# A change to a kernel

A Trainium2 kernel in raw Bass. Each change is traced through the code before it is run; then its result is given, and at the end why.

## The inputs

From the reference program:

~~~python
D_MODEL = 1024
BATCH = 1
SEQ = 256
DEPTH = 2
CHUNK = 64
N_MIXERS = 2
POOL_WINDOWS = (2, 4, 8, 16)
N_POOL_GROUPS = len(POOL_WINDOWS)
POOL_GROUP_DIM = D_MODEL // N_POOL_GROUPS
HEAD_DIM = 64
N_HEADS = D_MODEL // HEAD_DIM
Q_BLOCK = 128
D_FF_DENSE = ((8 * D_MODEL // 3 + 127) // 128) * 128
N_EXPERTS = 8
TOP_K = 2
D_FF_EXPERT = 7 * D_MODEL // 2
RMS_EPS = 1e-6
N_POOL_LAYERS = (DEPTH + 1) // 2
N_ATTN_LAYERS = DEPTH // 2
N_DENSE_LAYERS = (DEPTH + 1) // 2
N_MOE_LAYERS = DEPTH // 2
NEG_INF = -1e30
kernel_name = "hybrid_pool_fox_moe_trunk"
_drawn_inputs = setup_inputs
def setup_inputs(seed: int = 0) -> dict:
    key = jax.random.key(seed)
    ks = jax.random.split(key, 16)
    D, H = D_MODEL, N_HEADS
    def nrm(k, shape, fan_in):
        return jax.random.normal(k, shape, jnp.float32) * (fan_in ** -0.5)
    x = jax.random.normal(ks[0], (BATCH, SEQ, D), jnp.float32)
    norm_g = 1.0 + 0.05 * jax.random.normal(ks[1], (DEPTH, 4, D), jnp.float32)
    pool_w = nrm(ks[2], (N_POOL_LAYERS, N_POOL_GROUPS, POOL_GROUP_DIM, POOL_GROUP_DIM), POOL_GROUP_DIM)
    pool_scale = 1.0 + 0.1 * jax.random.normal(ks[3], (N_POOL_LAYERS, D), jnp.float32)
    attn_w_in = nrm(ks[4], (N_ATTN_LAYERS, D, 3 * D + H), D)
    attn_b_f = 3.0 + 0.5 * jax.random.normal(ks[5], (N_ATTN_LAYERS, H), jnp.float32)
    attn_w_out = nrm(ks[6], (N_ATTN_LAYERS, D, D), D)
    ffn_w_gate = nrm(ks[7], (N_DENSE_LAYERS, D, D_FF_DENSE), D)
    ffn_w_up = nrm(ks[8], (N_DENSE_LAYERS, D, D_FF_DENSE), D)
    ffn_w_down = nrm(ks[9], (N_DENSE_LAYERS, D_FF_DENSE, D), D_FF_DENSE)
    moe_w_router = nrm(ks[10], (N_MOE_LAYERS, D, N_EXPERTS), D)
    moe_w_gate = nrm(ks[11], (N_MOE_LAYERS, N_EXPERTS, D, D_FF_EXPERT), D)
    moe_w_up = nrm(ks[12], (N_MOE_LAYERS, N_EXPERTS, D, D_FF_EXPERT), D)
    moe_w_down = nrm(ks[13], (N_MOE_LAYERS, N_EXPERTS, D_FF_EXPERT, D), D_FF_EXPERT)
    return {"x": x, "norm_g": norm_g, "pool_w": pool_w, "pool_scale": pool_scale,
            "attn_w_in": attn_w_in, "attn_b_f": attn_b_f, "attn_w_out": attn_w_out,
            "ffn_w_gate": ffn_w_gate, "ffn_w_up": ffn_w_up, "ffn_w_down": ffn_w_down,
            "moe_w_router": moe_w_router, "moe_w_gate": moe_w_gate,
            "moe_w_up": moe_w_up, "moe_w_down": moe_w_down}
def setup_inputs(seed=0):
    import zlib
    import numpy as np
    out = dict(_drawn_inputs(seed))
    spreads = {}
    factors = {}
    for name, (base, spread) in spreads.items():
        noise = np.random.default_rng([zlib.crc32(name.encode()), seed]).standard_normal(out[name].shape)
        drawn = base * np.exp(spread * noise) if base else spread * noise
        out[name] = __import__('jax').numpy.asarray(drawn.astype(out[name].dtype))
    for name, factor in factors.items():
        out[name] = (out[name] * factor).astype(out[name].dtype)
    return out
~~~

## The kernel

This version passes the check below. Parts that the changes do not touch are left out, as marked.

~~~python
from contextlib import ExitStack, nullcontext
import numpy as np
import concourse.bass as bass
from concourse import mybir
P = 128
D = 1024
KB = D // P
T = 256
TB = T // P
HALF = 512
POOL_WINDOWS = (2, 4, 8, 16)
POOL_G = len(POOL_WINDOWS)
H = 16
HD = D // H
# ... lines 15 to 20 left out
E = 8
# ... lines 22 to 25 left out
UNIT = 2048
RAW_SLOTS = 10
EXTRA_SLOTS = 5
# ... lines 29 to 31 left out
QK_U0 = V_U0 + 4
# ... lines 33 to 35 left out
PAIRS = E // 2
# ... lines 37 to 45 left out
LAST_YG = 10
# ... lines 47 to 60 left out
    for tb in range(TB):
        for i, to in enumerate((sel, sel2)):
# ... lines 63 to 65 left out
    for tb in range(TB):
# ... lines 67 to 74 left out
    for tb in range(TB):
# ... lines 76 to 83 left out
def is_pair(p, n):
    return isinstance(p, int) and p == n
# ... lines 86 to 89 left out
def trunk(nc, x_d, norm_g, pool_w, pool_scale, w_in, b_f, w_out, ffn_gate, ffn_up, ffn_down,
# ... lines 91 to 98 left out
    with ExitStack() as ctx:
        def sb(name, shape, dt=f32):
            return ctx.enter_context(nc.sbuf_tensor(name, shape, dt))
        def sem(name):
            return ctx.enter_context(nc.semaphore(name))
        with nc.sbuf_tensor("order", [P, 8], f32) as order, nc.sbuf_tensor("order_i", [P, 8], u32) as order_i:
            pass
# ... lines 106 to 108 left out
        root_t = sb("root_t", [P, 8, TB])
        rstd = sb("rstd", [P, 8, TB])
        gain_t6 = sb("gain_t6", [P, KB])
        bf = sb("bf", [H, 1])
        with nc.sbuf_tensor("raw_lo", [P, RAW_SLOTS, UNIT], f32r) as raw_lo:
            pass
        raw = sb("raw", [P, RAW_SLOTS, UNIT])
        w_hi = sb("w_hi", [P, SPLIT_SLOTS, UNIT], f32r)
        x = sb("x", [P, TB, D])
        xn = sb("xn", [P, TB, D])
        with nc.sbuf_tensor("x_t", [P, KB, T], f32) as x_t:
# ... lines 120 to 133 stand in the diff
        with nc.sbuf_tensor("gain", [P, 2, D], f32) as gain:
            pass
        h_b = sb("h_b", [P, KB, CAP_B])
        aT_b = sb("aT_b", [P, HALF])
        gain_last = sb("gain_last", [P, D])
# ... lines 139 to 141 left out
        with nc.sbuf_tensor("aT_b2", [P, HALF], f32) as aT_b2:
            pass
        aT_hi = sb("aT_hi", [P, HALF], f32r)
        aT_lo = sb("aT_lo", [P, HALF], f32r)
        with nc.sbuf_tensor("small_w", [P, KB, H + E], f32) as small_w:
            pass
# ... lines 148 to 152 left out
        with nc.sbuf_tensor("bands", [P, POOL_G, 3 * P], f32) as bands, \
                nc.sbuf_tensor("scale", [P, D], f32) as scale:
            pass
        with ExitStack() as attn:
            def sa(name, shape, dt=f32):
                return attn.enter_context(nc.sbuf_tensor(name, shape, dt))
            with nc.sbuf_tensor("w_hi_q", [P, UNIT], f32r) as w_hi_q:
                pass
            qk = sa("qk", [P, 2 * T])
# ... lines 162 to 172 left out
            with nc.sbuf_tensor("w_hi_h", [P, UNIT], f32r) as w_hi_h:
                pass
            head_row = sa("head_row", [LO_ROW + H, H, P], f32r)
            with nc.sbuf_tensor("silu_w", [P, HALF], f32) as silu_w, nc.sbuf_tensor("act_w", [P, HALF], f32) as act_w, \
                    nc.sbuf_tensor("aT_hi_w", [P, HALF], f32r) as aT_hi_w, \
                    nc.sbuf_tensor("aT_lo_w", [P, HALF], f32r) as aT_lo_w:
                pass
            with nc.sbuf_tensor("h_whole", [P, KB, T], f32) as h_whole:
                pass
            o_lo = sa("o_lo", [P, KB, T], f32r)
            with nc.sbuf_tensor("norm_rows", [KB, P], f32) as norm_rows, nc.sbuf_tensor("ident8", [KB, KB], f32) as ident8:
                pass
            with nc.sbuf_tensor("w_hi_v", [P, UNIT], f32r) as w_hi_v:
# ... lines 186 to 213 left out
        with nc.sbuf_tensor("raw_extra_lo", [P, EXTRA_SLOTS - 1, UNIT], f32r) as raw_extra_lo:
            pass
        raw_extra = sb("raw_extra", [P, EXTRA_SLOTS - 1, UNIT])
        bank = [ctx.enter_context(nc.psum_tensor(f"bank{i}", [P, HALF], f32)) for i in range(8)]
# ... lines 218 to 223 left out
        def last_out(tb, half):
            return bank[(3, 5, 6, 7)[2 * tb + half]][:, :]
# ... lines 226 to 228 left out
        unit_used = sem("unit_used")
# ... lines 230 to 253 left out
        sqrt_done = sem("sqrt_done")
        gain_in = [sem("gain_in0"), sem("gain_in1")]
        out_in = sem("out_in")
        sq_done = sem("sq_done")
# ... lines 258 to 264 left out
        yg_done = sem("yg_done")
        x_done = sem("x_done")
# ... lines 267 to 271 left out
        small_hi = sem("small_hi")
        small_lo = sem("small_lo")
        f_psum = sem("f_psum")
        fz_done = sem("fz_done")
        fe_done = sem("fe_done")
# ... lines 277 to 282 stand in the diff
        mx_done = sem("mx_done")
        exp_done = sem("exp_done")
        p_done = sem("p_done")
        pT_psum = sem("pT_psum")
# ... lines 287 to 306 left out
        he_hi_done = sem("he_hi_done")
        he_lo_done = sem("he_lo_done")
        ye_act = sem("ye_act")
        ye_dve = sem("ye_dve")
# ... lines 311 to 316 stand in the diff
        landed, on_slot = [], [0] * RAW_SLOTS
        for u in range(MOE_U0):
            on_slot[u % RAW_SLOTS] += 32 if QK_U0 <= u < OUT_U0 else 16
            landed.append(on_slot[u % RAW_SLOTS])
# ... lines 321 to 394 left out
        def sq_at(n, tb):
            if n == 0:
                return tb + 1
            if n == 7:
                return 20 + 2 * tb + 2
            before, pre = 2 + 6 * ((n - 1) // 2), n % 2 == 0
            if n < 3 or n > 4:
                return before + (4 + tb + 1 if pre else 2 * tb + 2)
            return before + 3 * tb + (3 if pre else 2)
# ... lines 404 to 414 left out
            return tb_of(b) + 1 if phase == 1 else 2 + 4 * (phase - 2) + b + 1
        def tb_of(b):
            return b // 2
        def input_bank(phase, b):
# ... lines 419 to 424 stand in the diff
            def rows(w, first, blocks, col, n):
                return w[first * P:(first + blocks) * P, col:col + n].rearrange("(b p) n -> p b n", p=P)
            def row_pairs(w, first):
                return w[first * P:(first + 2) * P, :].rearrange("(p b) n -> p (b n)", b=2)[:, None, :]
            def load(u, src, n):
                if u >= RAW_SLOTS:
                    sp.wait_ge(unit_used, u - RAW_SLOTS + 1)
                sp.dma_start(part(raw, u % RAW_SLOTS, n), src).then_inc(raw_in[u % RAW_SLOTS], 16)
            for tb in range(TB):
                sp.dma_start(x[:, tb, :], x_d[0, tb * P:(tb + 1) * P, :]).then_inc(x_in[tb], 16)
            sp.dma_start(bands[:, :, :], bands_d).then_inc(bands_in, 16)
            load(0, pool_w[0].rearrange("g (b p) n -> p (g b) n", p=P), FG)
            sp.dma_start(scale[:, :], pool_scale.to_broadcast([P, D])).then_inc(scale_in, 16)
            sp.dma_start(gain[:, 1, :], norm_g[0, 1:2, :].to_broadcast([P, D])).then_inc(pool_gain_in, 16)
            sp.dma_start(consts[:, :], consts_d).then_inc(consts_in, 16)
            sp.dma_start(gain_t[:, :], norm_g[0, 2, :].rearrange("(k p) -> p k", p=P),
# ... lines 441 to 443 left out
            sp.dma_start(small_w[:, :, 0:H],
                         w_in[0, :, 3 * D:3 * D + H].rearrange("(k p) n -> p k n", p=P)).then_inc(small_in, 16)
# ... lines 446 to 449 left out
            sp.dma_start(bf[:, :], b_f.rearrange("o h -> h o")).then_inc(small_in, 16)
# ... lines 451 to 461 left out
            for j in range(H // 2):
                u = QK_U0 + j
                sp.wait_ge(unit_used, u - RAW_SLOTS + 1)
                for i in range(2):
                    sp.dma_start(part(raw, u % RAW_SLOTS, T)[:, :, i * P:(i + 1) * P],
                                 rows(w_in[0], 0, KB, i * D + j * P, P)).then_inc(raw_in[u % RAW_SLOTS], 16)
# ... lines 468 to 471 left out
            def raw_free(p, j):
                pair, at = divmod(j, PAIR_UNITS)
                if at < ROUND_UNITS:
                    sp.wait_ge(unit_used, p * ROUND_UNITS + (pair * ROUND_UNITS + MOE_U0 + at + 1))
                else:
                    sp.wait_ge(b_used, p * (2 * ROUND_UNITS) + (pair * 2 * ROUND_UNITS + used_b(0, at)))
            def load_e(p, j, src, n):
# ... lines 479 to 481 left out
                elif EXPERT_RING[j] < RAW_SLOTS:
                    sp.wait_ge(unit_used, MOE_U0 - RAW_SLOTS + EXPERT_RING[j] + 1)
                else:
                    sp.wait_ge(*[(unit_used, OUT_U0), (unit_used, OUT_U0 + 1), (unit_used, MOE_U0), (x_done, 6),
                                 (x_done, 6)][EXPERT_RING[j] - RAW_SLOTS])
                sp.dma_start(blocks_of(raw_slot(s), n), src).then_inc(raw_in[s], 16)
            def expert_a(p, e, ahead=0):
                at = ahead * 2 * ROUND_UNITS
                gate_e, up_e, down_e = matrix(moe_gate, e), matrix(moe_up, e), matrix(moe_down, e)
                for s in range(-1, N_BG):
# ... lines 492 to 501 left out
                    if s >= 0 and halves_a(s) == 2:
                        for u in range(2):
                            load_e(p, at + j_down(s, 1) + u, row_pairs(down_e, KB * s + 4 + 2 * u), UNIT)
            def expert_b(p, e):
                gate_e, up_e, down_e = matrix(moe_gate, e), matrix(moe_up, e), matrix(moe_down, e)
                for s in range(-1, N_BG):
                    if s < N_BG - 1:
                        n, blocks = b_cols(s + 1), KB // units_b(s + 1)
                        for u in range(units_b(s + 1)):
                            load_e(p, j_gate_b(s + 1) + u, rows(gate_e, blocks * u, blocks, (s + 1) * D, n), n)
                        for u in range(units_b(s + 1)):
                            load_e(p, j_up_b(s + 1) + u, rows(up_e, blocks * u, blocks, (s + 1) * D, n), n)
                    if s >= 0:
                        for u in range(units_b(s)):
                            load_e(p, j_down_b(s) + u, row_pairs(down_e, KB * s + 2 * u), UNIT)
            def of_table(at):
                return sp.value_load(rtab_i[0:1, bass.ds(at, 1)], min_val=0, max_val=E - 1)
            expert_a(0, 0)
            sp.wait_ge(rtab_done, 1)
            pairs = sp.value_load(rtab_i[0:1, 0:1], min_val=PAIRS, max_val=PAIRS + X_PAIRS)
            with sp.Fori(0, pairs) as p:
# ... lines 523 to 534 stand in the diff
                sc.wait_ge(raw_in[source], arrived)
                if used is not None:
                    sc.wait_ge(unit_used, used)
                nc.scalar.activation(to, raw_slot(source), ACT.Copy).then_inc(hi_ready, 1)
            def hi(u):
                split_hi(hi_slot(u), slot_of(u), landed[u], hi_free(u))
            def squares(n, tb):
                if n:
                    sc.wait_ge(x_done, n - 2 + tb + 1)
                if n == 6 and tb == 1:
                    sc.wait_ge(x_front, 1)
                    sc.wait_ge(sq_done, sq_at(6, 0))
                nc.scalar.activation(ye[:, :] if n == 6 else xn[:, tb, :], x[:, tb, :], ACT.Square,
                                     accum_out=sums[:, n, tb, 0:1]).then_inc(sq_done, 1)
            def post_squares(n, tb, source, ready, squared, after=None):
                sc.wait_ge(*ready)
                for half in range(2):
                    if half == 1 and after is not None:
                        sc.wait_ge(yg_done, after)
                    nc.scalar.activation(squared(tb, half), source(tb, half), ACT.Square,
                                         accum_out=sums[:, n, tb, half:half + 1]).then_inc(sq_done, 1)
            def in_xn(tb, half):
                return xn[:, tb, half * HALF:(half + 1) * HALF]
# ... lines 558 to 561 left out
            def input_hi(phase, blocks=range(TB)):
                for b in [2 * tb + i for tb in blocks for i in range(2)]:
                    sc.wait_ge(tr_done, 4 * phase + b + 1)
                    nc.scalar.activation(input_part(h_hi, phase, b), bank_blocks(phase, b),
                                         ACT.Copy).then_inc(h_hi_done, 1)
            def gained(k, columns, tb):
                return nc.scalar.activation(h_whole[:, k, tb * P:(tb + 1) * P], columns, ACT.Copy, scale=gain_t[:, k:k + 1])
            def pooled_squares(tb):
                for half in range(2):
                    sc.wait_ge(y_done, 2 * tb + half + 1)
                    nc.scalar.activation(in_v(tb, half), in_y(tb, half), ACT.Square,
                                         accum_out=sums[:, 1, tb, half:half + 1]).then_inc(sq_done, 1)
            def dense_hi(tb):
# ... lines 575 to 578 left out
                nc.scalar.activation(h_hi[:, :, tok], h_whole[:, :, tok], ACT.Copy).then_inc(h_hi_done, 1)
# ... lines 580 to 586 left out
            for half in range(2):
                cols = slice(half * HALF, (half + 1) * HALF)
                nc.scalar.activation(xn[:, 0, cols], x[:, 0, cols], ACT.Copy, scale=rstd[:, 0, 0:1]).then_inc(xn_half, 1)
# ... lines 590 to 593 left out
            for b in (2, 3):
                sc.wait_ge(tr_done, b + 1)
                for i in range(4):
                    k = 4 * (b - 2) + i
                    step = nc.scalar.activation(h_whole[:, k, P:T], bank[b][:, i * P:(i + 1) * P], ACT.Copy,
                                                scale=gain_t0[:, k:k + 1])
# ... lines 600 to 621 left out
            def silu_dense(s, tb):
# ... lines 623 to 631 left out
                else:
                    nc.scalar.activation(silu_d[tb][:, :], bank[tb][:, :], ACT.Silu,
                                         scale=rstd[:, 2, tb:tb + 1]).then_inc(silu_done, 1)
            def aT_high(to, q):
                sc.wait_ge(aT_psum, q)
                nc.scalar.activation(to[:, :], bank[2][:, :], ACT.Copy).then_inc(aT_hi_done, 1)
            def aT_high_dense(s, tb):
# ... lines 639 to 642 left out
                elif s > 0:
                    sc.wait_ge(unit_used, u_down(s - 1) + units_f(s - 1))
                nc.scalar.activation(aT_dense(s, tb)[0][:, :], bank[2 + tb][:, :], ACT.Copy).then_inc(aT_hi_done, 1)
# ... lines 646 to 677 left out
            nc.scalar.activation(fe[:, :], fe[:, :], ACT.Exp, scale=-1.0).then_inc(fe_done, 1)
            sc.wait_ge(fe_done, 1)
            nc.scalar.activation(fl[:, :], fe[:, :], ACT.Ln, bias=1.0).then_inc(fl_done, 1)
            for half in range(2):
                sc.wait_ge(unit_used, V_U0 + half + 3)
                for tb in range(TB):
                    nc.scalar.activation(v[:, tb, half * HALF:(half + 1) * HALF], bank[4 + 2 * tb + half][:, :],
                                         ACT.Copy).then_inc(v_done, 1)
                if half == 0:
                    hi(QK_U0 + 1)
            def pT_copy(j):
                for i in range(2):
                    sc.wait_ge(pT_psum, 2 * j + i + 1)
                    if j > 0:
                        sc.wait_ge(o_psum, j)
                    nc.scalar.activation(pT[:, i, :], bank[4 + i][:, 0:3 * P], ACT.Copy).then_inc(pT_done, 1)
            def out_hi(j):
                sc.wait_ge(o_psum, j + 1)
# ... lines 696 to 705 stand in the diff
                for i in range(2):
                    for b in range(TB):
                        sc.wait_ge(mx_done, 2 * j + i + 1)
                        nc.scalar.activation(logit[:, i, b * P:(2 * b + 1) * P], logit[:, i, b * P:(2 * b + 1) * P],
                                             ACT.Exp, bias=nmx[:, j, 2 * i + b:2 * i + b + 1],
                                             accum_out=den[:, j, 2 * i + b:2 * i + b + 1]).then_inc(exp_done, 1)
            hi(OUT_U0 + 2)
            pT_copy(H // 2 - 1)
            out_hi(H // 2 - 1)
            hi(OUT_U0 + 3)
            def attn_out(tb, half):
                return bank[(3, 7, 1, 2)[2 * tb + half]][:, :]
            hi(MOE_U0)
            sc.wait_ge(eps_done, 1)
            nc.scalar.activation(root_t[:, 6, 1:2], root_t[:, 7, 0:1], ACT.Sqrt).then_inc(sqrt_done, 1)
            post_squares(5, 0, attn_out, (y0_psum, 3), in_xn, after=7)
            for half in range(2):
                sc.wait_ge(*((out_half, 1), (unit_used, MOE_U0))[half])
                nc.scalar.activation(in_xn(1, half), attn_out(1, half), ACT.Square,
                                     accum_out=sums[:, 5, 1, half:half + 1]).then_inc(sq_done, 1)
                if half == 0:
                    sc.wait_ge(sq_done, sq_at(5, 1) - 1)
# ... lines 728 to 730 left out
            sc.wait_ge(sq_done, sq_at(5, 1))
            nc.scalar.activation(root_t[:, 5, 0:1], sums[:, 5, 1, 1:2], ACT.Sqrt, scale=1.0 / D,
                                 bias=root_t[:, 6, 0:1]).then_inc(sqrt_done, 1)
            def residual_copied(tb):
                for b in (2 * tb, 2 * tb + 1):
                    sc.wait_ge(tr_done, 4 * 3 + b + 1)
                    nc.scalar.activation(input_part(x_t, 3, b), bank_blocks(3, b), ACT.Copy).then_inc(x_t_done, 1)
# ... lines 738 to 740 left out
            sc.wait_ge(sq_done, sq_at(6, 1))
            sc.wait_ge(x_done, 6)
            nc.scalar.activation(root_t[:, 5, :], sums[:, 6, :, 0], ACT.Sqrt, scale=1.0 / D,
                                 bias=root_t[:, 7, 0:1]).then_inc(sqrt_done, 1)
            for j in range(1, 3):
                hi(MOE_U0 + j)
            def he_hi(p, ahead=0):
                for i in range(2):
                    sc.wait_ge(he_psum, p * 3 + (3 * ahead + i + 1))
                    nc.scalar.activation(h_e[:, 0, 4 * i:4 * i + 4, :], bank_blocks(3, 6 + i),
                                         ACT.Copy).then_inc(he_hi_done, 1)
# ... lines 752 to 757 left out
            def pair(p):
# ... lines 759 to 769 left out
                def silu_halves(s):
                    for h in range(halves_a(s)):
                        sc.wait_ge(unit_used, used(last_gate(s)))
                        sc.wait_ge(act_done, q0 + (2 * s - 1 + h if s else 0))
                        nc.scalar.activation(silu_a[h][:, :], bank[gate_bank[h]][:, :], ACT.Silu).then_inc(silu_done, 1)
                def aT_high_a(s, h):
                    if h == 1:
                        sc.wait_ge(unit_used, used(j_down(s, 0) + 1))
                    elif s > 0:
                        sc.wait_ge(unit_used, used(j_down(s - 1, 1) + 1))
# ... lines 780 to 782 left out
                for s in range(N_BG):
                    hi_to(min(before_transpose(s) + 2, ROUND_UNITS - 1))
                    aT_high_a(s, 0)
                    if s == 1:
                        sc.wait_ge(gT_psum, p * 2 + 1)
                        nc.scalar.activation(gselT[:, :], bank[3][:, 0:T], ACT.Copy).then_inc(gT_done, 1)
# ... lines 789 to 794 left out
                nc.scalar.activation(h_b[:, :, :], bank[6][:, :].rearrange("p (k c) -> p k c", c=CAP_B),
                                     ACT.Copy).then_inc(h_b_done, 1)
                sc.wait_ge(unit_used, used(ROUND_UNITS - 1))
                nc.scalar.activation(ye[:, 0:HALF], bank[4][:, :], ACT.Copy).then_inc(ye_act, 1)
                for s in range(N_BG):
# ... lines 800 to 803 left out
                    if s == 0:
                        sc.wait_ge(gT_psum, p * 2 + 2)
                        nc.scalar.activation(gselT[:, :], bank[3][:, 0:T], ACT.Copy).then_inc(gT_done, 1)
                if is_pair(p, PAIRS - 1):
                    sc.wait_ge(pairs_done, 1)
                    pairs[0] = pair_count(sc, rtab_i)
                with pair_follows(sc, p, pairs):
# ... lines 811 to 816 stand in the diff
                    hi_e(ROUND_UNITS + 2)
                    hi_e(ROUND_UNITS + 3)
            for p in range(PAIRS):
                pair(p)
# ... lines 821 to 837 stand in the diff
            def link(ins):
                steps[0] += 1
                ins.then_inc(dve, 1)
                ve.wait_ge(dve, steps[0])
# ... lines 842 to 845 left out
            def lo(u):
                split_lo(hi_slot(u), slot_of(u), u + 1 - WHOLE_UNITS)
            def lo_half(u, half):
                cols = slice(half * (UNIT // 2), (half + 1) * (UNIT // 2))
# ... lines 850 to 854 left out
            def root(n, first, blocks=1):
                m, m4, r, t, p = (root_t[:, i, first:first + blocks] for i in range(5))
                total = sums[:, n, first:first + blocks, 0]
                ve.wait_ge(sq_done, sq_at(n, first + blocks - 1))
# ... lines 859 to 874 left out
                last = nc.vector.scalar_tensor_tensor(rstd[:, n, first:first + blocks], p, -15.0 / 16, r,
# ... lines 876 to 882 left out
            def quick_root(n, first, blocks, sqrt_at, mean=False):
                m, half_m, r, t, s = (root_t[:, i, first * (blocks > 1):first * (blocks > 1) + blocks] for i in (0, 1, 2, 3, 5))
                total = sums[:, n, first:first + blocks, 0]
                ve.wait_ge(sq_done, sq_at(n, first + blocks - 1))
                if n % 2:
                    link(nc.vector.tensor_tensor(total, total, sums[:, n, first:first + blocks, 1], ALU.add))
                if mean:
                    nc.vector.tensor_scalar(m, total, 1.0 / D, EPS, ALU.mult, ALU.add).then_inc(mean_done, 1)
                link(nc.vector.tensor_scalar(half_m, total, -0.5 / D, -0.5 * EPS, ALU.mult, ALU.add))
                ve.wait_ge(sqrt_done, sqrt_at)
# ... lines 893 to 899 left out
            def gain_landed(n):
                ve.wait_ge(gain_in[n % 2], 16 * (n // 2 - (1 if n % 2 == 0 else 0)))
            def norm_x(n, tb):
                gain_landed(n)
                nc.vector.scalar_tensor_tensor(xn[:, tb, :], x[:, tb, :], rstd[:, n, tb:tb + 1],
                                               gain[:, n % 2, :], ALU.mult, ALU.mult).then_inc(xn_done, 1)
            def add_normed(n, tb, scaled):
                nc.vector.scalar_tensor_tensor(x[:, tb, :], scaled[:, tb, :], rstd[:, n, tb:tb + 1], x[:, tb, :],
                                               ALU.mult, ALU.add).then_inc(x_done, 1)
# ... lines 909 to 923 left out
            yg = [0]
# ... lines 925 to 1061 left out
            link(nc.vector.tensor_scalar(fz[:, :], bank[1][0:H, 0:T], bf[:, 0:1], None, ALU.add))
            nc.vector.scalar_tensor_tensor(fe[:, :], fz[:, :], -1.0, fz[:, :], ALU.mult, ALU.max).then_inc(fz_done, 1)
            link(nc.vector.tensor_scalar(fz[:, :], fz[:, :], -1.0, 0.0, ALU.mult, ALU.max))
            lo(QK_U0)
# ... lines 1066 to 1074 left out
                                    ALU.subtract).then_inc(ncT_done, 1)
            lo(QK_U0 + 1)
            def out_lo(j):
                ve.wait_ge(o_hi_done, j + 1)
# ... lines 1079 to 1088 stand in the diff
                    if j > 0:
                        ve.wait_ge(pT_psum, 2 * (j - 1) + i + 1)
                    for b in range(TB):
                        step = nc.vector.tensor_tensor_reduce(
                            out=logit[:, i, b * P:(2 * b + 1) * P], in0=bank[1 + i][:, b * P:(2 * b + 1) * P],
                            in1=consts[:, C_MASK + b * P:C_MASK + (2 * b + 1) * P], scale=1.0, scalar=NEG_INF,
# ... lines 1095 to 1127 left out
            def scaled_half(half):
                cols = slice(half * HALF, (half + 1) * HALF)
                ve.wait_ge(sq_done, sq_at(5, 1) - 1 + half)
                nc.vector.tensor_tensor(v[:, 1, cols], attn_out(1, half), gain[:, 1, cols],
                                        ALU.mult).then_inc(yg_done, 1)
                yg[0] += 1
            def added_half(half):
                cols = slice(half * HALF, (half + 1) * HALF)
                scaled_ready()
                nc.vector.scalar_tensor_tensor(x[:, 1, cols], v[:, 1, cols], rstd[:, 5, 1:2], x[:, 1, cols], ALU.mult,
                                               ALU.add).then_inc((x_front, x_done)[half], 1)
# ... lines 1139 to 1150 left out
            nc.vector.tensor_tensor(xn[:, 1, :], x[:, 1, :], gain[:, 0, :], ALU.mult).then_inc(xn_done, 1)
            nc.vector.tensor_tensor(xn[:, 0, HALF:D], x[:, 0, HALF:D], gain[:, 0, HALF:D], ALU.mult).then_inc(xn_done, 1)
# ... lines 1153 to 1218 left out
            def pair(p):
# ... lines 1220 to 1237 left out
                def gated_halves(s):
                    for h in range(halves_a(s)):
                        ve.wait_ge(silu_done, q0 + (2 * s + h + 1))
                        ve.wait_ge(unit_used, used(last_up(s)))
# ... lines 1242 to 1262 left out
                ve.wait_ge(unit_used, used(ROUND_UNITS - 1))
                nc.vector.tensor_copy(ye[:, HALF:D], bank[5][:, :]).then_inc(ye_dve, 1)
# ... lines 1265 to 1276 left out
                if is_pair(p, PAIRS - 1):
# ... lines 1278 to 1287 left out
            for p in range(PAIRS):
                pair(p)
            with ve.If(pairs[0] > PAIRS):
                with ve.Fori(PAIRS, pairs[0]) as p:
# ... lines 1292 to 1313 stand in the diff
            def three(out, a_hi, a_lo, b_hi, b_lo, first, last):
                mm(out, a_hi, b_hi, start=first, stop=False)
                mm(out, a_hi, b_lo, start=False, stop=False)
                return mm(out, a_lo, b_hi, start=False, stop=last)
            def keep_warm(n, source=ident, to=bank[0]):
                for _ in range(n):
                    mm(to[:, 0:P], source, source, start=True, stop=True)
# ... lines 1321 to 1323 left out
            def input_transposed(phase, tb):
                if phase > 1:
                    pe.wait_ge(xn_done, 2 * (phase - 2) + tb + 1)
                source = x if phase == 1 else xn
                for i in range(2):
                    if phase == 1:
                        pe.wait_ge((x_half, x_done)[i], tb + 1)
# ... lines 1331 to 1348 left out
            mm(bank[7][:, 0:KB], norm_rows[:, :], ident8[:, :], start=True, stop=True).then_inc(row_psum, 1)
# ... lines 1350 to 1357 left out
            def pool_mixed(tb, groups):
                tok = slice(tb * P, (tb + 1) * P)
                for g in groups:
# ... lines 1361 to 1366 left out
                    if g % 2 == 1:
                        step.then_inc((pool_psum, (y0_psum, unit_used)[tb])[g // 2], 1)
# ... lines 1369 to 1403 left out
            def ffn_wide(u, i, banks, free):
                hi, lo = weights(u + i, HALF)
# ... lines 1406 to 1423 left out
            def ffn_down(s, i, blocks, between=None):
                hi, lo = weights(u_down(s) + i, D)
# ... lines 1426 to 1467 left out
            def v_unit(i, blocks=range(TB)):
                hi, lo = weights(V_U0 + i, HALF)
# ... lines 1470 to 1475 left out
                if TB - 1 in blocks:
                    step.then_inc(unit_used, 1)
# ... lines 1478 to 1507 left out
            def head_outputs(j):
                if j > 0:
                    pe.wait_ge(o_lo_done, j)
                for i in range(2):
                    pe.wait_ge(pT_done, 2 * j + i + 1)
                    c = (2 * j + i) * HD
                    to = bank[6][i * HD:(i + 1) * HD, :]
                    mm(to[:, 0:T], v[:, 0, c:c + HD], pT[:, i, 0:T], start=True, stop=False)
                    step = mm(to[:, P:T], v[:, 1, c:c + HD], pT[:, i, T:3 * P], start=False, stop=True)
                step.then_inc(o_psum, 1)
            for j in range(H // 2):
                hi, lo = weights(QK_U0 + j, T)
# ... lines 1520 to 1527 stand in the diff
                if j > 0:
                    pe.wait_ge(mx_done, 2 * (j - 1) + 2)
                else:
                    pe.wait_ge(ncT_done, 1)
                    pe.wait_ge(heads_in, 16)
                for b in range(TB):
                    for i in range(2):
                        mm(logits(i, b), head_row[:, 2 * j + i, :], ncT2[:, 0:(b + 1) * P], start=b == 0, stop=False)
                if j > 0:
                    heads_transposed(j - 1)
                pe.wait_ge(q_done, j + 1)
                pe.wait_ge(k_done, j + 1)
                for b in range(TB):
                    for i in range(2):
                        h0 = i * HD
                        step = mm(logits(i, b), qk[h0:h0 + HD, b * P:(b + 1) * P], qk[h0:h0 + HD, T:T + (b + 1) * P],
                                  start=False, stop=b == TB - 1)
                        if b == TB - 1:
                            step.then_inc(s_psum, 1)
                if j > 0:
                    head_outputs(j - 1)
            def out_part(w, tb):
                hi, lo = weights(OUT_U0 + w, D)
# ... lines 1551 to 1561 left out
                if tb == 1:
                    step.then_inc(unit_used, 1)
# ... lines 1564 to 1576 left out
            def residual_transposed(tb):
                for i in range(2):
                    if tb == 1:
                        keep_warm(WARM[2 + 2 * i])
                    pe.wait_ge(*((x_done, 5), (x_done, 5), (x_front, 1), (x_done, 6))[2 * tb + i])
# ... lines 1582 to 1623 left out
            def expert_in(p, j, s, banks, units, tokens=None):
                n = b_cols(s)
                for u in units:
                    if tokens is not None and u in (0, 2):
                        pe.wait_ge(he_lo_done, tokens + u // 2)
                    hi, lo = weights_e(p, j + u, n)
# ... lines 1630 to 1640 left out
            def pair(p):
# ... lines 1642 to 1683 left out
                def down_a(s, h):
                    pe.wait_ge(aT_lo_done, q0 + (2 * s + h + 1))
                    for i in range(2):
                        hi, lo = weights_e(p, j_down(s, h) + i, D)
# ... lines 1688 to 1786 left out
        def _(po):
            free = {3: (x_done, 2), 4: (x_done, 2), 5: (x_done, 4), 6: (xn_done, 2), 7: (he_lo_done, 2)}
            for n in range(3, 8):
                po.wait_ge(*free[n])
                po.dma_start(gain[:, n % 2, :],
                             norm_g[n // 4, n % 4:n % 4 + 1, :].to_broadcast([P, D])).then_inc(gain_in[n % 2], 16)
                if n == 6:
                    po.wait_ge(gain_in[0], 32)
                    po.wait_ge(x_done, 5)
                    nc.gpsimd.tensor_tensor(xn[:, 0, 0:HALF], x[:, 0, 0:HALF], gain[:, 0, 0:HALF],
                                            ALU.mult).then_inc(xn_done, 1)
                if n == 4:
                    po.wait_ge(unit_used, V_U0 + 2)
                    po.dma_start(head_row[:, :, :], heads_d.bitcast(f32r)).then_inc(heads_in, 16)
# ... lines 1801 to 1804 left out
            po.wait_ge(pairs_done, 1)
            nc.gpsimd.tensor_tensor(more, incl, big, ALU.subtract).then_inc(pool_step, 1)
            po.wait_ge(pool_step, 1)
# ... lines 1808 to 1810 left out
            po.wait_ge(pool_step, 3)
            nc.gpsimd.tensor_tensor(shift, shift, most, ALU.subtract).then_inc(pool_step, 1)
            po.wait_ge(rank_copied, 2)
            nc.gpsimd.tensor_tensor(over[:, :, :], rank[:, :, :], cap[:, None, :].to_broadcast([P, TB, E]),
                                    ALU.subtract).then_inc(pool_step, 1)
            po.wait_ge(pool_step, 5)
# ... lines 1817 to 1819 left out
            po.wait_ge(pool_step, 7)
            nc.gpsimd.tensor_tensor(over[:, :, :], over[:, :, :], shift[:, None, :].to_broadcast([P, TB, E]),
                                    ALU.mult).then_inc(pool_step, 1)
            po.wait_ge(pool_step, 8)
            nc.gpsimd.tensor_tensor(rank[:, :, :], rank[:, :, :], over[:, :, :], ALU.add).then_inc(pool_step, 1)
            po.wait_ge(pool_step, 9)
            nc.gpsimd.tensor_tensor(prod[:, :, :, :], m12[:, :, :, :],
                                    rank[:, :, None, :].to_broadcast([P, TB, 2, E]), ALU.mult).then_inc(pool_step, 1)
            po.wait_ge(pool_step, 10)
            nc.gpsimd.tensor_tensor(prod[:, :, :, 0:4], prod[:, :, :, 0:4], prod[:, :, :, 4:8],
                                    ALU.add).then_inc(pool_step, 1)
            po.wait_ge(pool_step, 11)
            nc.gpsimd.tensor_tensor(prod[:, :, :, 0:2], prod[:, :, :, 0:2], prod[:, :, :, 2:4],
                                    ALU.add).then_inc(pool_step, 1)
            po.wait_ge(pool_step, 12)
            nc.gpsimd.tensor_tensor(gpos[:, :, :], prod[:, :, :, 0], prod[:, :, :, 1], ALU.add).then_inc(pool_step, 1)
            po.wait_ge(pool_step, TABLE_STEPS)
# ... lines 1837 to 1840 left out
            po.wait_ge(pool_step, TABLE_STEPS + 4)
            po.wait_ge(gates_done, 1)
            for tb in range(TB):
                for i, to in enumerate((gsel, sel2)):
                    nc.gpsimd.tensor_tensor(to[:, tb, :], to[:, tb, :], gate[:, tb, i:i + 1].to_broadcast([P, P]),
                                            ALU.mult).then_inc(pool_step, 1)
            po.wait_ge(pool_step, TABLE_STEPS + 8)
            nc.gpsimd.tensor_tensor(gsel[:, :, :], gsel[:, :, :], sel2[:, :, :], ALU.add).then_inc(pool_step, 1)
            nc.gpsimd.tensor_scalar(gpos[:, :, :], gpos[:, :, :], float(-P), None, ALU.add).then_inc(sel_done, 1)
            po.wait_ge(pool_step, FIRST_STEPS)
            po.wait_ge(rtab_done, 1)
            pairs = po.value_load(rtab_i[0:1, 0:1], min_val=PAIRS, max_val=PAIRS + X_PAIRS)
            factor = rstd[:, 6, :, None].to_broadcast([P, TB, P])
            with po.Fori(0, pairs) as p:
                po.wait_ge(gT_psum, p * 2 + 1)
                po.wait_ge(sel_done, p * 2 + 1)
                select(po, nc.gpsimd, pool_step, p * (2 * SELECT_STEPS) + FIRST_STEPS, gpos, gpos_next, slots_step[:, 0, :, :], gate,
                       factor, sel, sel2, gsel, iota_b[:, :], sel_ready, sel_done, ALU)
                po.wait_ge(gT_psum, p * 2 + 2)
# ... lines 1860 to 1865 stand in the diff
    s, t = np.arange(P)[:, None], np.arange(P)[None, :]
    c = np.zeros((P, C_ALL), np.float32)
    c[:, C_IDENT:C_IDENT + P] = s == t
    c[:, C_ONES:C_ONES + P] = 1
# ... lines 1870 to 1874 left out
    tok = np.arange(T)
    bands = np.zeros((P, POOL_G, 3 * P), np.float32)
    for g, w in enumerate(POOL_WINDOWS):
        full = ((tok[:, None] <= tok[None, :]) & (tok[:, None] > tok[None, :] - w)) / np.minimum(tok + 1, w)[None, :]
        full = full - np.eye(T)
        bands[:, g, 0:T] = full[0:P]
        bands[:, g, T:] = full[P:, P:]
# ... lines 1882 to 1897 left out
~~~

## The check

Each version is built for the chip and then run in the instruction-level simulator with its race detector on. The run must end, and the outputs must be finite and agree with the reference within bounds. A version can fail by a data race, a semaphore race, a deadlock, NaN or inf, wrong values, a read of memory that it has not written, or a refusal by the build. The simulator fills memory that was never written with NaN and refuses most reads of bytes that still belong to an earlier tile.

## Change 1, to the kernel above

~~~diff
--- before.py
+++ after.py
@@ -120,14 +120,15 @@
             pass
         with nc.sbuf_tensor("h_e", [P, 2, KB, P], f32r) as h_e:
             pass
-        h_hi = sb("h_hi", [P, KB, T], f32r)
-        with nc.sbuf_tensor("raw_h", [P, UNIT], f32) as raw_h:
-            pass
-        with nc.sbuf_tensor("raw_h_lo", [P, UNIT], f32r) as raw_h_lo:
-            pass
-        with nc.sbuf_tensor("pool_y", [P, TB, D], f32) as pool_y:
-            pass
-        h_lo = sb("h_lo", [P, KB, T], f32r)
+        with nc.sbuf_tensor("h_front", [P, KB, T], f32r):
+            with nc.sbuf_tensor("raw_h", [P, UNIT], f32) as raw_h:
+                pass
+            with nc.sbuf_tensor("raw_h_lo", [P, UNIT], f32r) as raw_h_lo:
+                pass
+            with nc.sbuf_tensor("pool_y", [P, TB, D], f32) as pool_y:
+                pass
+        h_both = sb("h_both", [P, 2, KB, T], f32r)
+        h_hi, h_lo = (h_both[:, i, :, :] for i in range(2))
         with nc.sbuf_tensor("o_hi", [P, KB, T], f32r) as o_hi:
             pass
         y = sb("y", [P, TB, D])
@@ -277,6 +278,9 @@
         fl_done = sem("fl_done")
         ncT_done = sem("ncT_done")
         v_done = sem("v_done")
+        q_psum = sem("q_psum")
+        q_part = sem("q_part")
+        k_part = sem("k_part")
         q_done = sem("q_done")
         k_done = sem("k_done")
         s_psum = sem("s_psum")
@@ -311,6 +315,8 @@
         sc_psum = sem("sc_psum")
         acc_done = sem("acc_done")
         last_psum = sem("last_psum")
+        last_copied = sem("last_copied")
+        last_scaled = sem("last_scaled")
         down_half = sem("down_half")
         sel_ready = sem("sel_ready")
         pool_step = sem("pool_step")
@@ -419,6 +425,8 @@
             return (3, 7, 1, 2)[b] if phase == 3 and b < 4 else b
         def bank_blocks(phase, b):
             return bank[input_bank(phase, b)][:, :].rearrange("p (b n) -> p b n", n=T if phase == 0 else P)
+        out_parts = [(0, slice(0, HALF // 2)), (0, slice(HALF // 2, HALF)), (0, slice(HALF, D)),
+                     (1, slice(0, HALF)), (1, slice(HALF, D))]
         block = ctx.enter_context(nc.Block())
         @block.sync
         def _(sp):
@@ -523,12 +531,10 @@
                 expert_b(p, of_table(p + (1 + PAIRS + X_PAIRS)))
                 with sp.If(p < pairs - 1):
                     expert_a(p, of_table(p + 2), 1)
-            for tb in range(TB):
-                for half in range(2):
-                    cols = slice(half * HALF, (half + 1) * HALF)
-                    sp.wait_ge(x_done, 2 * 3 + 2 * tb + half + 1)
-                    sp.dma_start(out_d[0, tb * P:(tb + 1) * P, cols], x[:, tb, cols]).then_inc(out_in, 16)
-            sp.wait_ge(out_in, 16 * 2 * TB)
+            for n, (tb, cols) in enumerate(out_parts):
+                sp.wait_ge(x_done, 2 * 3 + n + 1)
+                sp.dma_start(out_d[0, tb * P:(tb + 1) * P, cols], x[:, tb, cols]).then_inc(out_in, 16)
+            sp.wait_ge(out_in, 16 * len(out_parts))
         @block.scalar
         def _(sc):
             def split_hi(to, source, arrived, used):
@@ -696,10 +702,12 @@
                 nc.scalar.activation(o_hi[:, j, :], bank[6][:, 0:T], ACT.Copy).then_inc(o_hi_done, 1)
             for j in range(H // 2):
                 hi(QK_U0 + j + 2)
-                sc.wait_ge(unit_used, QK_U0 + j + 1)
+                sc.wait_ge(q_psum, j + 1)
                 if j > 0:
                     sc.wait_ge(s_psum, 2 * j)
-                nc.scalar.activation(qk[:, 0:T], bank[0][:, 0:T], ACT.Copy, scale=HD ** -0.5).then_inc(q_done, 1)
+                nc.scalar.activation(qk[:, 0:T], bank[0][:, T:2 * T], ACT.Copy, scale=HD ** -0.5).then_inc(q_part, 1)
+                sc.wait_ge(unit_used, QK_U0 + j + 1)
+                nc.scalar.activation(qk[:, T:2 * T], bank[3][:, T:2 * T], ACT.Copy).then_inc(k_part, 1)
                 if j > 0:
                     pT_copy(j - 1)
                     out_hi(j - 1)
@@ -811,6 +819,9 @@
                     hi_e(ROUND_UNITS)
                     he_hi(p, 1)
                     hi_e(ROUND_UNITS + 1)
+                if is_pair(p, PAIRS - 1):
+                    sc.wait_ge(sqrt_done, 3)
+                    nc.scalar.activation(root_t[:, 6, 1:2], root_t[:, 7, 0:1], ACT.Sqrt).then_inc(sqrt_done, 1)
                 sc.wait_ge(b_used, used_b(p, 2 * ROUND_UNITS - 1))
                 nc.scalar.activation(ye[:, 0:HALF], bank[4][:, :], ACT.Copy).then_inc(ye_act, 1)
                 with pair_follows(sc, p, pairs):
@@ -821,17 +832,14 @@
             with sc.If(pairs[0] > PAIRS):
                 with sc.Fori(PAIRS, pairs[0]) as p:
                     pair(p)
-            sc.wait_ge(sqrt_done, 3)
-            nc.scalar.activation(root_t[:, 6, 1:2], root_t[:, 7, 0:1], ACT.Sqrt).then_inc(sqrt_done, 1)
             for tb in range(TB):
                 for half in range(2):
                     sc.wait_ge(last_psum, 2 * tb + half + 1)
-                    if half == 1:
-                        sc.wait_ge(yg_done, LAST_YG + 2 * tb + 1)
                     nc.scalar.activation(in_y(tb, half), last_out(tb, half), ACT.Square,
                                          accum_out=sums[:, 7, tb, half:half + 1]).then_inc(sq_done, 1)
             sc.wait_ge(mean_done, 2)
             nc.scalar.activation(root_t[:, 5, :], root_t[:, 0, :], ACT.Sqrt).then_inc(sqrt_done, 1)
+            nc.scalar.activation(in_xn(1, 1), last_out(1, 1), ACT.Copy).then_inc(last_copied, 1)
         @block.vector
         def _(ve):
             steps = [0]
@@ -1079,10 +1087,11 @@
                 nc.vector.tensor_tensor(o_lo[:, j, :], bank[6][:, 0:T], o_hi[:, j, :].bitcast(f32),
                                         ALU.subtract).then_inc(o_lo_done, 1)
             for j in range(H // 2):
-                ve.wait_ge(unit_used, QK_U0 + j + 1)
-                if j > 0:
-                    ve.wait_ge(s_psum, 2 * j)
-                nc.vector.tensor_copy(qk[:, T:2 * T], bank[3][:, 0:T]).then_inc(k_done, 1)
+                ve.wait_ge(q_part, j + 1)
+                nc.vector.scalar_tensor_tensor(qk[:, 0:T], bank[0][:, 0:T], HD ** -0.5, qk[:, 0:T], ALU.mult,
+                                               ALU.add).then_inc(q_done, 1)
+                ve.wait_ge(k_part, j + 1)
+                nc.vector.tensor_tensor(qk[:, T:2 * T], bank[3][:, 0:T], qk[:, T:2 * T], ALU.add).then_inc(k_done, 1)
                 lo(QK_U0 + j + 2)
                 for i in range(2):
                     ve.wait_ge(s_psum, 2 * j + i + 1)
@@ -1292,22 +1301,19 @@
                     pair(p)
             assert yg[0] == LAST_YG
             gain_landed(7)
-            for tb in range(TB):
-                for half in (1, 0):
-                    cols = slice(half * HALF, (half + 1) * HALF)
-                    ve.wait_ge(last_psum, 2 * tb + half + 1)
-                    if half == 0:
-                        ve.wait_ge(sq_done, sq_at(7, tb) - 1)
-                    nc.vector.tensor_tensor(xn[:, tb, cols], last_out(tb, half), gain[:, 1, cols],
-                                            ALU.mult).then_inc(yg_done, 1)
-            yg[0] += 4
+            for tb, half in ((0, 0), (0, 1), (1, 0)):
+                cols = slice(half * HALF, (half + 1) * HALF)
+                ve.wait_ge(sq_done, sq_at(7, tb) - 1 + half)
+                nc.vector.tensor_tensor(xn[:, tb, cols], last_out(tb, half), gain[:, 1, cols],
+                                        ALU.mult).then_inc(yg_done, 1)
+            yg[0] += 3
             quick_root(7, 0, TB, 5, True)
             scaled_ready()
-            for tb in range(TB):
-                for half in range(2):
-                    cols = slice(half * HALF, (half + 1) * HALF)
-                    nc.vector.scalar_tensor_tensor(x[:, tb, cols], xn[:, tb, cols], rstd[:, 7, tb:tb + 1],
-                                                   x[:, tb, cols], ALU.mult, ALU.add).then_inc(x_done, 1)
+            for n, (tb, cols) in enumerate(out_parts):
+                if n == len(out_parts) - 1:
+                    ve.wait_ge(last_scaled, 1)
+                nc.vector.scalar_tensor_tensor(x[:, tb, cols], xn[:, tb, cols], rstd[:, 7, tb:tb + 1],
+                                               x[:, tb, cols], ALU.mult, ALU.add).then_inc(x_done, 1)
         @block.tensor
         def _(pe):
             mm = nc.tensor.matmul
@@ -1520,8 +1526,10 @@
                 for i in range(2):
                     for k in range(KB):
                         cols = slice(i * P, (i + 1) * P)
-                        step = three(bank[3 * i][:, 0:T], hi[:, k, cols], lo[:, k, cols],
-                                     h_hi[:, k, :], h_lo[:, k, :], k == 0, k == KB - 1)
+                        mm(bank[3 * i][:, :], hi[:, k, cols], h_both[:, :, k, :], start=k == 0, stop=False)
+                        step = mm(bank[3 * i][:, 0:T], lo[:, k, cols], h_hi[:, k, :], start=False, stop=k == KB - 1)
+                    if i == 0:
+                        step.then_inc(q_psum, 1)
                 step.then_inc(unit_used, 1)
                 def logits(i, b):
                     return bank[1 + i][:, b * P:b * P + (b + 1) * P]
@@ -1860,6 +1868,10 @@
                 po.wait_ge(sel_done, p * 2 + 2)
                 assert select(po, nc.gpsimd, pool_step, p * (2 * SELECT_STEPS) + (FIRST_STEPS + SELECT_STEPS), gpos, gpos_next,
                               slots_step[:, 1, :, :], gate, factor, sel, sel2, gsel, iota_a, sel_ready, sel_done, ALU) == SELECT_STEPS
+            po.wait_ge(gain_in[1], 16 * 3)
+            po.wait_ge(last_copied, 1)
+            nc.gpsimd.tensor_tensor(xn[:, 1, HALF:D], xn[:, 1, HALF:D], gain[:, 1, HALF:D],
+                                    ALU.mult).then_inc(last_scaled, 1)
 _INS = ["x", "norm_g", "pool_w", "pool_scale", "attn_w_in", "attn_b_f", "attn_w_out", "ffn_w_gate", "ffn_w_up",
         "ffn_w_down", "moe_w_router", "moe_w_gate", "moe_w_up", "moe_w_down"]
 def _constants():
~~~

### Trace

1. Hunks, in the diff's order.
- SBUF: `h_hi` and `h_lo` become views of `h_both` `[P, 2, KB, T]`; `h_front` is a placeholder around `raw_h`, `raw_h_lo`, `pool_y`.
- New semaphores `q_psum`, `q_part`, `k_part`, `last_copied`, `last_scaled`.
- `out_parts` lists five column ranges; the SP output loop waits on `x_done` for each and ends on `out_in`.
- ACT, attention: copies bank 0 and bank 3 columns T:2T into `qk`.
- ACT, pairs: the early `Sqrt` moves into `pair(PAIRS - 1)`.
- ACT, tail: the `yg_done` wait goes and a copy of bank 7 into `xn` arrives.
- DVE, attention: two adds produce `qk`. DVE, tail: three gain products, five final adds.
- PE: one 512-column matmul plus one 256-column matmul per k; `q_psum`.
- Pool: final product on `xn[:, 1, HALF:D]`.

2. Layout. One `[KB, T]` plane is 8·256·4 = 8192 bytes. Before, `h_hi` sat at some base A and `h_lo` at A+8192, with `raw_h` (2048·4 = 8192), `raw_h_lo` and `pool_y` (2·1024·4 = 8192) also at A+8192. Now `h_front` holds A..A+8192 while those three are taken, so they again start at A+8192; after its release `h_both` takes A..A+16384. Plane 0 is A and plane 1 is A+8192. Each alias keeps its bytes, and total space does not move. The new names are access patterns, sliced as `part(raw, ...)[:, :, ...]` already is.

3. Do the new matmuls form the same sum? For i=0, k=0: `mm(bank[3 * i][:, :], hi[:, k, cols], h_both[:, :, k, :], start=k == 0, stop=False)` moves `[P, 2, 256]`, 512 columns with plane step 2048 elements, into a full 2 KiB bank. The Trainium skill's TensorE page gives a moving maximum of 128×512, so the size is legal. Columns 0:T receive hi·h_hi and T:2T receive hi·h_lo. Then lo·h_hi goes onto 0:T with `start=False`: the first matmul has set the bits on those columns, so it adds. At k=1..7 start is False and both halves add. The sum of halves is the three terms of the old `three`. No matmul with `stop=True` writes columns T:2T; the PSUM page of the Trainium skill says the last flag has no observable effect on hardware, and how the simulator treats it is not shown. Output is written 2-D and input 3-D with equal counts, 512; whether the builder compares rank is not printed.

4. Who reads h planes before they are written? `v_unit` on the same PE queue uses both planes in earlier units, and the producers' waits for them stand in omitted lines. The QK matmul reads the same two planes as before, so nothing new is asked of them.

5. Attention handshake, j=0. PE finishes bank 0, `q_psum`=1. ACT passes `sc.wait_ge(q_psum, j + 1)`, writes `qk[:, 0:T]` from bank 0 T:2T, `q_part`=1. DVE waits `q_part` 1 and adds bank 0 0:T times HD**-0.5; ACT scaled its half equally. PE is then on bank 3, another bank. ACT waits `unit_used` QK_U0+1, copies bank 3 T:2T, `k_part`=1; DVE adds. Thus ACT and DVE never touch bank 0 together: DVE starts after ACT's completion. While DVE reads bank 0, ACT reads bank 3, which is separate. Each DVE add has one PSUM input, which is legal.

6. The removed DVE waits were `unit_used` and `s_psum` 2j. Could DVE overwrite `qk` while logits j-1 read it? At j=3 ACT waits `s_psum` 6 before its first write, so `q_part` 4 and `k_part` 4 carry that. Bank reuse: PE at j+1 writes bank 0 and 3 after `pe.wait_ge(q_done, j + 1)` and `k_done`, which follow ACT's reads too. At j=7 those same waits stand before the out projection reuses bank 3. Closed.

7. Could the new DVE dependence on ACT form a cycle? ACT reaches `k_part` j+1 needing `hi(QK_U0+j+2)`, `q_psum`, `s_psum` 2j and `unit_used`, plus exps of j-1 that need `mx_done` 2j, all from DVE's trip j-1. PE's QK matmuls of trip j need no DVE work of trip j. `pT_copy(j-1)` stands after `k_part` in ACT, so it does not hold DVE's top. DVE's probability lines are omitted, but ACT's path to `k_part` names none of trip j's. No cycle in the printed lines.

8. Early `Sqrt`. It runs once, only for integer p=3, after `sqrt_done` reaches 3; the count becomes 4. The register loop fails `isinstance(p, int)`. The final one makes 5, and `quick_root(7, 0, TB, 5, True)` asks for 5. `root_t[:, 6, 1:2]` is outside the 0,1,2,3,5 rows of `quick_root`. The count is one increment at each stage, as before.

9. ACT/DVE tail. ACT squares banks 3, 5, 6, 7 and `sq_done` goes 21, 22, 23, 24. DVE waits `sq_at(7, tb) - 1 + half`: 22-1=21 for (0,0), 22 for (0,1), 24-1=23 for (1,0). Each DVE read comes after ACT's read of that bank, so the removed `yg_done` wait, which had kept ACT behind DVE, is no longer needed. Bank 7 is read only by ACT now. `yg` is 10+3=13, matching three increments.

10. `xn[:, 1, HALF:D]`: ACT writes it after `mean_done` 2, last_psum 4 and the square; earlier PE reads of `xn` precede `last_psum` in PE order. Pool waits `gain_in[1]` 48 (n = 3, 5, 7: three DMAs of 16) and `last_copied` 1, both met once. Its product is SBUF only, which Pool may touch. DVE waits `last_scaled` at n=4 and reads that range only there. Is ACT's copy blocked by DVE? It follows the sqrt, which needs only `mean_done`; DVE's earlier parts do not need the copy.

11. Output. `x_done` is 6 before the tail; five adds give 7..11, and SP waits 7..11 with the same list in the same order. Ranges 0:256, 256:512, 512:1024, 0:512, 512:1024 cover both token blocks. `out_in` reaches 80 = 16·5, waited only at the full total.

12. Weighing. Riskiest is the shared in-place use of `qk` and the full-width banks 0 and 3; `q_part`/`k_part` behind `s_psum` and PE's waits on `q_done` and `k_done` close it. A leftover uncertainty is the builder's view of the 3-D moving operand against a 2-D bank. The printed lines point to a pass.

Verdict before the run: it passes the check (chance of passing: 86 in 100).

### Result

The version passed the check.

## Why change 1 passed

A near version read memory that it had not written, or went out of bounds:

~~~text
RuntimeError: Attempt to read data for sbuf tensor h_both (id: 22) accessed memory that's potentially conflicting with
  - h_hi (line 101, 
~~~

From that version to this one:

~~~diff
--- before.py
+++ after.py
@@ -121,14 +121,13 @@
         with nc.sbuf_tensor("h_e", [P, 2, KB, P], f32r) as h_e:
             pass
-        with nc.sbuf_tensor("h_both", [P, 2, KB, T], f32r) as h_both:
-            pass
-        h_hi = sb("h_hi", [P, KB, T], f32r)
-        with nc.sbuf_tensor("raw_h", [P, UNIT], f32) as raw_h:
-            pass
-        with nc.sbuf_tensor("raw_h_lo", [P, UNIT], f32r) as raw_h_lo:
-            pass
-        with nc.sbuf_tensor("pool_y", [P, TB, D], f32) as pool_y:
-            pass
-        h_lo = sb("h_lo", [P, KB, T], f32r)
+        with nc.sbuf_tensor("h_front", [P, KB, T], f32r):
+            with nc.sbuf_tensor("raw_h", [P, UNIT], f32) as raw_h:
+                pass
+            with nc.sbuf_tensor("raw_h_lo", [P, UNIT], f32r) as raw_h_lo:
+                pass
+            with nc.sbuf_tensor("pool_y", [P, TB, D], f32) as pool_y:
+                pass
+        h_both = sb("h_both", [P, 2, KB, T], f32r)
+        h_hi, h_lo = (h_both[:, i, :, :] for i in range(2))
         with nc.sbuf_tensor("o_hi", [P, KB, T], f32r) as o_hi:
             pass
~~~

The place where this change could most easily have broken is the tensor that the wide matmul reads. `mm(bank[3 * i][:, :], hi[:, k, cols], h_both[:, :, k, :], ...)` streams both planes through one name. In the near version `h_both` was a placeholder released at once, and `h_hi` and `h_lo` were then allocated over its bytes. Their writes went to `h_hi` and `h_lo`, so the read under `h_both` was refused: the message says that it "accessed memory that's potentially conflicting with" `h_hi`. This rule comes from the message and the check: bytes are read under the tensor that owns them.

Here `h_both = sb("h_both", [P, 2, KB, T], f32r)` is the one live tensor, and `h_hi, h_lo = (h_both[:, i, :, :] for i in range(2))` are views of it, so writer and reader share a name. `h_front` keeps the first 8192 bytes per partition occupied while `raw_h`, `raw_h_lo` and `pool_y` are placed, so those aliases still start where plane 1 starts.

The other risks close too. `q_part` and `k_part` follow ACT's `s_psum` wait, so DVE does not overwrite `qk` under the previous logits. In the tail, DVE reads each bank after the `sq_done` increment of the ACT square that read it.

On a chip. No chip run of this version is shown, and a pass in the simulator leaves that open.

The trace in hindsight. The forecast was right. Step 2 found the layout, and step 4 touched the name that decides the case without saying that views of one tensor make the read legal.

Step 6 holds. PE's waits on `q_done` j+1 and `k_done` j+1 stand after trip j's QK matmuls, so they guard trip j+1's writes, and at j=7 they guard the out projection's reuse of bank 3, the first of the banks 3, 7, 1 and 2 that `attn_out` uses in the order of (tb, half).

Step 7 rested on left-out DVE lines. Step 4 left the producers' waits unseen. The result settles step 3's and step 12's doubt about rank: the builder took the 3-D operand.

To carry over. When one instruction is made to read two buffers as one, check that the wide name is the live tensor and the old names are views of it, since the simulator refuses most reads through one tensor's name of bytes that were written under another's; check also that placeholders aliased onto the second buffer keep their start.
